# A change to a kernel

A Trainium2 kernel in Tile. Each change is traced through the code before it is run; then its result is given, and at the end why.

## The reference

~~~python
import jax, jax.numpy as jnp
from jax import lax
import numpy as np
D_MODEL = 2048
BATCH = 1
SEQ = 1024
DEPTH = 1
DEC_BATCH = 1
DEC_SEQ = 256
PAST_LEN = 128
HEAD_DIM = 128
N_HEADS_A = 8
N_KV_A = 2
N_HEADS_B = 8
D_A = N_HEADS_A * HEAD_DIM
D_KV_A = N_KV_A * HEAD_DIM
D_B = N_HEADS_B * HEAD_DIM
D_MIX = D_A + D_B
D_IN = D_A + 2 * D_KV_A + D_A + 4 * D_B
N_META = 16
GRID_W = 64
WIN_R_MAX = 8
WIN_C = 16
Q_BLOCK = 128
ROPE_THETA = 10000.0
EPS = 1e-6
kernel_name = "hymba_gqa_natten_encoder"
def rms_norm(x, w):
    xf = x.astype(jnp.float32)
    y = xf * lax.rsqrt(jnp.mean(xf * xf, axis=-1, keepdims=True) + EPS)
    return (y * w.astype(jnp.float32)).astype(x.dtype)
def split_points():
    sizes = [D_A, D_KV_A, D_KV_A, D_A, D_B, D_B, D_B, D_B]
    pts, acc = [], 0
    for s in sizes[:-1]:
        acc += s
        pts.append(acc)
    return pts
def axial_rope_tables(n_tok):
    t = jnp.arange(n_tok, dtype=jnp.int32)
    row = jnp.concatenate([jnp.full((N_META,), -1, jnp.int32), t // GRID_W]).astype(jnp.float32)
    col = jnp.concatenate([jnp.arange(N_META, dtype=jnp.int32), t % GRID_W]).astype(jnp.float32)
    half = HEAD_DIM // 2
    inv_freq = ROPE_THETA ** (-jnp.arange(0, half, 2, dtype=jnp.float32) / half)
    ang_r = row[:, None] * inv_freq[None, :]
    ang_c = col[:, None] * inv_freq[None, :]
    return (jnp.cos(ang_r), jnp.sin(ang_r), jnp.cos(ang_c), jnp.sin(ang_c))
def _rotate(x, cos, sin):
    x1, x2 = jnp.split(x, 2, axis=-1)
    c = cos[None, :, None, :]
    s = sin[None, :, None, :]
    return jnp.concatenate([x1 * c - x2 * s, x1 * s + x2 * c], axis=-1)
def apply_axial_rope(x, tabs):
    cr, sr, cc, sc = tabs
    xr, xc = jnp.split(x.astype(jnp.float32), 2, axis=-1)
    return jnp.concatenate([_rotate(xr, cr, sr), _rotate(xc, cc, sc)], axis=-1).astype(x.dtype)
def global_gqa(q, k, v):
    B, N = q.shape[0], q.shape[1]
    G = N_HEADS_A // N_KV_A
    scale = HEAD_DIM ** -0.5
    def attend(qb):
        L = qb.shape[1]
        qg = qb.reshape(B, L, N_KV_A, G, HEAD_DIM)
        s = jnp.einsum('blkgd,bskd->bkgls', qg, k).astype(jnp.float32) * scale
        p = jax.nn.softmax(s, axis=-1).astype(v.dtype)
        o = jnp.einsum('bkgls,bskd->blkgd', p, v)
        return o.reshape(B, L, D_A)
    o_meta = attend(q[:, :N_META])
    S = N - N_META
    nb = S // Q_BLOCK
    q_blocks = q[:, N_META:].reshape(B, nb, Q_BLOCK, N_HEADS_A, HEAD_DIM).transpose(1, 0, 2, 3, 4)
    o_real = lax.map(attend, q_blocks)
    o_real = o_real.transpose(1, 0, 2, 3).reshape(B, S, D_A)
    return jnp.concatenate([o_meta, o_real], axis=1)
def neighbourhood_tables(n_tok):
    rows = n_tok // GRID_W
    kr = min(WIN_R_MAX, rows)
    t = jnp.arange(n_tok, dtype=jnp.int32)
    r = t // GRID_W
    c = t % GRID_W
    r0 = jnp.clip(r - kr // 2, 0, rows - kr)
    c0 = jnp.clip(c - WIN_C // 2, 0, GRID_W - WIN_C)
    kr_idx = r0[:, None] + jnp.arange(kr, dtype=jnp.int32)[None, :]
    kc_idx = c0[:, None] + jnp.arange(WIN_C, dtype=jnp.int32)[None, :]
    key_idx = (kr_idx[:, :, None] * GRID_W + kc_idx[:, None, :]).reshape(n_tok, kr * WIN_C)
    off_r = kr_idx - r[:, None] + (WIN_R_MAX - 1)
    off_c = kc_idx - c[:, None] + (WIN_C - 1)
    bias_idx = (off_r[:, :, None] * (2 * WIN_C - 1) + off_c[:, None, :]).reshape(n_tok, kr * WIN_C)
    return key_idx, bias_idx
def neighbourhood_attention(q, k, v, rpb):
    B, N, H, Dh = q.shape
    S = N - N_META
    key_idx, bias_idx = neighbourhood_tables(S)
    W = key_idx.shape[1]
    rpb_flat = rpb.reshape(H, -1).astype(jnp.float32)
    scale = Dh ** -0.5
    qm, km, vm = q[:, :N_META], k[:, :N_META], v[:, :N_META]
    kx, vx = k[:, N_META:], v[:, N_META:]
    sm = jnp.einsum('bqhd,bkhd->bhqk', qm, km).astype(jnp.float32) * scale
    o_meta = jnp.einsum('bhqk,bkhd->bqhd', jax.nn.softmax(sm, axis=-1).astype(v.dtype), vm)
    def attend(args):
        qb, kidx, bidx = args
        kg = kx[:, kidx]
        vg = vx[:, kidx]
        s_win = jnp.einsum('bqhd,bqwhd->bhqw', qb, kg).astype(jnp.float32) * scale + rpb_flat[:, bidx][None]
        s_meta = jnp.einsum('bqhd,bkhd->bhqk', qb, km).astype(jnp.float32) * scale
        p = jax.nn.softmax(jnp.concatenate([s_meta, s_win], axis=-1), axis=-1).astype(v.dtype)
        return (jnp.einsum('bhqk,bkhd->bqhd', p[..., :N_META], vm)
                + jnp.einsum('bhqw,bqwhd->bqhd', p[..., N_META:], vg))
    nb = S // Q_BLOCK
    q_blocks = q[:, N_META:].reshape(B, nb, Q_BLOCK, H, Dh).transpose(1, 0, 2, 3, 4)
    o_real = lax.map(attend, (q_blocks, key_idx.reshape(nb, Q_BLOCK, W), bias_idx.reshape(nb, Q_BLOCK, W)))
    o_real = o_real.transpose(1, 0, 2, 3, 4).reshape(B, S, H * Dh)
    return jnp.concatenate([o_meta.reshape(B, N_META, H * Dh), o_real], axis=1)
def encoder_layer(h, norm_w, w_in, q_norm_a, k_norm_a, q_norm_b, k_norm_b, rpb, w_out, rope_tabs):
    B, N, _ = h.shape
    u = rms_norm(h, norm_w) @ w_in.astype(h.dtype)
    qa, ka, va, za, qb, kb, vb, zb = jnp.split(u, split_points(), axis=-1)
    qa = apply_axial_rope(rms_norm(qa.reshape(B, N, N_HEADS_A, HEAD_DIM), q_norm_a), rope_tabs)
    ka = apply_axial_rope(rms_norm(ka.reshape(B, N, N_KV_A, HEAD_DIM), k_norm_a), rope_tabs)
    va = va.reshape(B, N, N_KV_A, HEAD_DIM)
    ya = global_gqa(qa, ka, va) * jax.nn.silu(za)
    qb = rms_norm(qb.reshape(B, N, N_HEADS_B, HEAD_DIM), q_norm_b)
    kb = rms_norm(kb.reshape(B, N, N_HEADS_B, HEAD_DIM), k_norm_b)
    vb = vb.reshape(B, N, N_HEADS_B, HEAD_DIM)
    yb = neighbourhood_attention(qb, kb, vb, rpb) * jax.nn.silu(zb)
    y = jnp.concatenate([ya, yb], axis=-1) @ w_out.astype(h.dtype)
    return h + y
def setup_inputs(seed: int = 0) -> dict:
    key = jax.random.key(seed)
    ks = jax.random.split(key, 12)
    f32 = jnp.float32
    return {
        "x_prompt": jax.random.normal(ks[0], (BATCH, SEQ, D_MODEL), f32),
        "x_sample": jax.random.normal(ks[1], (DEC_BATCH, DEC_SEQ, D_MODEL), f32),
        "meta_tokens": jax.random.normal(ks[2], (N_META, D_MODEL), f32),
        "norm_w": 1.0 + 0.02 * jax.random.normal(ks[3], (DEPTH, D_MODEL), f32),
        "w_in": jax.random.normal(ks[4], (DEPTH, D_MODEL, D_IN), f32) * D_MODEL ** -0.5,
        "q_norm_a": 1.0 + 0.02 * jax.random.normal(ks[5], (DEPTH, HEAD_DIM), f32),
        "k_norm_a": 1.0 + 0.02 * jax.random.normal(ks[6], (DEPTH, HEAD_DIM), f32),
        "q_norm_b": 1.0 + 0.02 * jax.random.normal(ks[7], (DEPTH, HEAD_DIM), f32),
        "k_norm_b": 1.0 + 0.02 * jax.random.normal(ks[8], (DEPTH, HEAD_DIM), f32),
        "rpb": 0.1 * jax.random.normal(ks[9], (DEPTH, N_HEADS_B, 2 * WIN_R_MAX - 1, 2 * WIN_C - 1), f32),
        "w_out": jax.random.normal(ks[10], (DEPTH, D_MIX, D_MODEL), f32) * D_MIX ** -0.5,
    }
def reference(x_prompt, x_sample, meta_tokens, norm_w, w_in, q_norm_a, k_norm_a, q_norm_b, k_norm_b, rpb, w_out):
    def encode(x):
        B, S, _ = x.shape
        meta = jnp.broadcast_to(meta_tokens.astype(x.dtype)[None], (B, N_META, D_MODEL))
        h = jnp.concatenate([meta, x], axis=1)
        tabs = axial_rope_tables(S)
        for l in range(DEPTH):
            h = encoder_layer(h, norm_w[l], w_in[l], q_norm_a[l], k_norm_a[l],
                              q_norm_b[l], k_norm_b[l], rpb[l], w_out[l], tabs)
        return h[:, N_META:]
    y_prompt = encode(x_prompt)
    y_sample = encode(x_sample)
    return (y_prompt, y_sample)
_drawn_inputs = setup_inputs
def setup_inputs(seed=0):
    import zlib
    import numpy as np
    out = dict(_drawn_inputs(seed))
    spreads = {}
    factors = {'norm_w': 8.0,
     'q_norm_a': 8.0,
     'k_norm_a': 8.0,
     'q_norm_b': 8.0,
     'k_norm_b': 8.0,
     'rpb': 8.0}
    for name, (base, spread) in spreads.items():
        noise = np.random.default_rng([zlib.crc32(name.encode()), seed]).standard_normal(out[name].shape)
        drawn = base * np.exp(spread * noise) if base else spread * noise
        out[name] = __import__('jax').numpy.asarray(drawn.astype(out[name].dtype))
    for name, factor in factors.items():
        out[name] = (out[name] * factor).astype(out[name].dtype)
    return out
~~~

## The kernel

This version passes the check below. Parts that the changes do not touch are left out, as marked.

~~~python
from contextlib import ExitStack
import numpy as np
import concourse.bacc as bacc
import concourse.bass as bass
import concourse.bass_isa as bass_isa
import concourse.tile as tile
from concourse import mybir
from concourse.bass_utils import run_bass_kernel_spmd
from concourse.masks import make_identity
F32 = mybir.dt.float32
F32R = mybir.dt.float32r
BF16 = mybir.dt.bfloat16
# ... lines 13 to 32 left out
NH = 8
# ... lines 34 to 42 left out
WCH = 4
LAG = 6
TH = (NP + NS) // 2
NT = TH // P
FB = 512
FH = DM // 2
QA, KA, VA, ZA, QB_, KB, VB, ZB = 0, 8, 10, 12, 20, 28, 36, 44
AGAIN = {KA, VA, ZA} | {a + h for a in (QB_, KB, VB, ZB) for h in range(4, 8)}
class Kern:
    def __init__(self, tc, io):
        self.tc, self.nc, self.io = tc, tc.nc, io
    def split(self, hi, lo, full):
        nc = self.nc
        self.hi = nc.scalar.copy(hi, full).ins
        return nc.vector.tensor_tensor(out=lo, in0=full, in1=hi.bitcast(F32), op=ALU.subtract).ins
# ... lines 58 to 113 left out
    def square_x2(self, kt, rs):
        nc, n = self.nc, T2 // 2
        rb = self.scale2[0]
        for i, r in enumerate(rs):
            c = rb[:, n * i:n * i + n]
            with self.tc.issue_after(self.lasthi):
                nc.scalar.activation(c if kt == 0 else r, r, AF.Square, scale=DM ** -0.5)
            if kt:
                with self.tc.issue_after(self.lastsplit):
# ... lines 123 to 125 left out
    def load_all_x(self):
        nc = self.nc
        for kt in range(KT):
# ... lines 129 to 133 left out
            for h, l in ((ta[:, 0], ta[:, 1]), (tb[:, :NT2], tb[:, NX - NT2:])):
                r, n = l.bitcast(F32), l.shape[1]
                with self.tc.issue_after(self.early):
# ... lines 137 to 152 left out
    def strips(self, jobs, getx):
        nc, tc = self.nc, self.tc
        out = [[pool.tile([P, 512], F32, tag=tag, name="pp") for pool, tag in pools] for _, _, pools in jobs]
        for c in range(KT // WCH):
            ws = []
            for j, (s, _, _) in enumerate(jobs):
                wp = self.w if j < 2 else self.w1
                with tc.high_priority(offset=self.woff):
                    w = self.raw.tile([P, WCH, P], F32, tag="raw", name="wr")
                    cuts = ((0, 1), (1, WCH)) if self.projected == 3 and c == 0 and not self.second else ((0, WCH),)
                    for i, e in cuts:
                        self.lastw = nc.sync.dma_start(w[:, i:e], self.io["w_in"][s][:, c * WCH + i:c * WCH + e, :]).ins
                    wh = wp.tile([P, WCH, P], F32R, tag="wh", name="wh")
                    wl = wp.tile([P, WCH, P], F32R, tag="wl", name="wl")
                    if self.second and s not in AGAIN:
                        nc.sync.dma_start(wl[:].bitcast(F32), self.wld[s][:, c * WCH:(c + 1) * WCH, :])
                        nc.scalar.copy(wh[:], w[:])
                    else:
                        for i, e in cuts:
                            self.lastsplit = self.split(wh[:, i:e], wl[:, i:e], w[:, i:e])
                            self.lasthi = self.hi
                ws.append((wh, wl))
                if not self.second and s not in AGAIN:
                    nc.sync.dma_start(self.wld[s][:, c * WCH:(c + 1) * WCH, :], wl[:].bitcast(F32))
            for b in range(len(jobs[0][1])):
                for k in range(WCH):
# ... lines 179 to 181 left out
                    for (wh, wl), ps, (_, blocks, _) in zip(ws, out, jobs):
                        p, n = ps[b], blocks[b][1]
                        nc.tensor.matmul(p[:, :n], wh[:, k, :], xh[:, :n], start=first, stop=False)
                        nc.tensor.matmul(p[:, :n], wh[:, k, :], xl[:, :n], start=False, stop=False)
                        nc.tensor.matmul(p[:, :n], wl[:, k, :], xh[:, :n], start=False, stop=last)
        return out
    def qk_evac(self, ps, o, n, wc, rope, segs, full=None):
# ... lines 189 to 337 left out
        ps = self.sp.tile([P, 2, QB], F32, tag="sp", name="sp")
        ps = ps[:].rearrange("p a b -> p (a b)")
# ... lines 340 to 413 left out
    def bias_table(self, h, name, shape):
        tab = self.tab.tile([P, *shape], F32, tag="bt", name=name)
        with self.tc.issue_after(self.lastw):
# ... lines 417 to 450 left out
    def project(self, *parts):
        if not self.second:
            self.projected += len(parts)
            if self.projected > 18:
                next(self.sums, None)
# ... lines 456 to 458 left out
            if 0 <= kt < KT:
                with self.tc.issue_after(self.lastw):
# ... lines 461 to 466 left out
    def w_sums(self):
# ... lines 468 to 470 left out
        for k in range(8):
            for o in range(0, FH, FB):
# ... lines 473 to 477 left out
                yield
                with self.tc.issue_after(self.lastsplit):
# ... lines 480 to 485 left out
                yield
    def chunk1(self):
# ... lines 488 to 510 left out
                return kf, km.rearrange("p c m -> p (c m)")
            return s, [B0], evac
        def qb_strip(s, h, wc):
            q = self.s.tile([P, 2, QB], F32, tag="S", name="qs")
            q = q[:].rearrange("p a b -> p (a b)")
            def evac(ps):
                o, n = BQ
                self.qk_evac(ps[0], o, n, wc, None, [], q[:, :n])
                nc.sync.dma_start(self.qfd[h][:], q[:, NS:n])
                return q[:, :NS]
            return s, [BQ], evac
        def k_strip(s, g, wc, rope):
            kt_ = self.k.tile([P, 2, T1], F32R, tag="k1", name="kc1")
            def evac(ps):
                self.qk_evac(ps[0], 0, T1, wc, (ct, st) if rope else None, [(0, T1, kt_[:, 0, :], kt_[:, 1, :])])
                nc.sync.dma_start(self.kd[g][:], kt_[:, :, NS:].bitcast(F32))
                return kt_, self.copy_km(kt_[:, :, PM:])
            return s, [B0], evac
        def v_strip(s, g):
            loc = g > 1
            vs = self.v.tile([P, 2 if loc else 4, P], F32 if loc else F32R, tag="v0", name="vs")
            vm = self.v.tile([NMETA, 2, P], F32R, tag="vm1", name="vm")
            def evac(ps):
                vt = self.v_rows(ps[0], *B0)
                self.split(vm[:, 0:1, :], vm[:, 1:2, :], self.v_turn(vt, [PM], NMETA))
                if loc:
                    nc.scalar.copy(vs[:], self.v_turn(vt, [0, P]))
                else:
                    self.split(vs[:, :2, :], vs[:, 2:, :], self.v_turn(vt, [0, P]))
                self.rows_out(vt[:, NS:PM], C1P, self.vn[g], 0)
                for i, j in enumerate((0, 1, 0)):
                    nc.sync.dma_start(self.vmd[g][NMETA * i:NMETA * (i + 1)], vm[:, j, :].bitcast(F32))
                return vs, self.load_vm(g)
            return s, [B0], evac
        def q_strip(s, h, wc, rope):
            q = self.s.tile([P, 2, QB], F32R, tag="S", name="qs")
            def evac(ps):
                o, n = BQ
                qp = [self.ev.tile([P, C1P], F32R, tag="ev", name="qp") for _ in range(2)]
                self.qk_evac(ps[0], o, n, wc, (ct[:, o:o + n], st[:, o:o + n]) if rope else None,
                             [(0, NS, q[:, 0, :], q[:, 1, :]), (NS, C1P, qp[0][:], qp[1][:])])
                for i in range(2):
                    nc.sync.dma_start(self.qd[h][:, i, :], qp[i][:].bitcast(F32))
                return q
            return s, [BQ], evac
        def z_strip(s, h):
            z = self.mx.tile([P, QB], F32, tag="mx", name="zs")
            def evac(ps):
                zp = self.ev.tile([P, C1P], F32, tag="ev", name="zp")
                self.z_evac(ps[0], *BQ, [(0, NS, z[:]), (NS, C1P, zp[:])])
                nc.sync.dma_start(self.zd[h][:, :C1P], zp[:])
                return z
            return s, [BQ], evac
        def run(h, q, z, k, v, vm, tab):
            k, km = k
            ydst = self.yd[h // 8][:, NP // P:, h % 8, :]
            if tab is not None:
                self.attend_sample(q, z[:], k, km, v, vm[:], tab, ydst)
                return
            keys = [(k[:, 0, P * j:P * j + P], k[:, 1, P * j:P * j + P]) for j in range(2)]
            self.attend(q, z[:], keys, km, [(v[:, j, :], v[:, 2 + j, :]) for j in range(2)], vm[:], ydst)
        pr = self.project
        kw, qw, kwb, qwb = (self.nqkw[:, i:i + 1] for i in (1, 0, 3, 2))
        for g in range(2):
            if g == 0:
                self.consts = [(self.qkw[:], io["qkw"]), (ct, io["ropec"][:, :T1]), (st, io["ropes"][:, :T1])]
                k, (v, vm), z = pr(k_strip(KA, 0, kw, True), v_strip(VA, 0), z_strip(ZA, 0))
                self.woff = 300
            else:
                k, = pr(k_strip(KA + g, g, kw, True))
                (v, vm), = pr(v_strip(VA + g, g))
            for h in range(4 * g, 4 * g + 4):
                if h:
                    z, = pr(z_strip(ZA + h, h))
                q, = pr(q_strip(QA + h, h, qw, True))
                run(h, q, z, k, v, vm, None)
        for h in range(8):
            kj, qj = kb_strip(KB + h, 2 + h, kwb), qb_strip(QB_ + h, 8 + h, qwb)
            k, = pr(kj)
            vj, zj = v_strip(VB + h, 2 + h), z_strip(ZB + h, 8 + h)
# ... lines 591 to 600 stand in the diff
        self.second = True
        self.xs = {}
        self.rb, self.eb = self.scale2
        rope = self.tab.tile([P, 2, T2], F32, tag="bt", name="rope2")
        ct, st = rope[:, 0, :], rope[:, 1, :]
        self.consts = [(ct, io["ropec"][:, T1:]), (st, io["ropes"][:, T1:])]
        self.load_all_x()
        BL = [(0, NB), (NB, T2 - NB)]
        def k_first(g):
            t = self.k.tile([P, 2 * NP + 2 * NMETA], F32R, tag="k1", name="kf", align_bytes=ALIGN)
            k, m = (x.rearrange("p (i n) -> p i n", i=2) for x in (t[:, :2 * NP], t[:, 2 * NP:]))
            nc.sync.dma_start(k[:, :, :C1P].bitcast(F32), self.kd[g][:, :, :C1P])
            nc.sync.dma_start(m.bitcast(F32), self.kd[g][:, :, C1P:])
            return k, self.copy_km(m)
        def k_strip(s, g, wc, rope):
            k, km = k_first(g)
            def evac(ps):
                for p, (o, n) in zip(ps, BL):
                    rp = (ct[:, o:o + n], st[:, o:o + n]) if rope else None
                    self.qk_evac(p, o, n, wc, rp, [(0, n, k[:, 0, C1P + o:C1P + o + n], k[:, 1, C1P + o:C1P + o + n])])
                return k, km
            return s, BL, evac
        def v_rows_of(s, g):
            def evac(ps):
                for p, (o, n) in zip(ps, BL):
                    self.rows_out(self.v_rows(p, o, n), n, self.vn[g], C1P + o)
            return s, BL, evac
        def v_tiles(g):
            h, l = (self.v.tile([P, 8, P], F32R, tag=f"v{i}", name="va", align_bytes=ALIGN) for i in range(2))
            nc.sync.dma_start(l[:].bitcast(F32), self.vn[g][:].rearrange("(t p) d -> p t d", p=P))
            nc.scalar.copy(h[:], l[:].bitcast(F32))
            nc.vector.tensor_tensor(out=l[:], in0=l[:].bitcast(F32), in1=h[:].bitcast(F32), op=ALU.subtract)
            return [(h[:, j, :], l[:, j, :]) for j in range(8)], self.load_vm(g)
        def v_windows(h):
            v = []
            for i in range(2):
                t = self.v.tile([P, 8, P], F32, tag=f"v{i}", name="vw", align_bytes=ALIGN)
                for j in range(2):
                    o = 32 * WIN0[2 * i + j]
                    nc.sync.dma_start(t[:, 4 * j:4 * j + 4, :], self.vn[2 + h][:].rearrange("(t p) d -> p t d", t=4)[o:o + P])
                    v.append(t[:, 4 * j:4 * j + 4, :])
            return v, self.load_vm(2 + h)
        def q_strip(s, h, wc, rope):
            q = self.q.tile([P, 2, NP], F32R, tag="q", name="q", align_bytes=ALIGN)
            nc.sync.dma_start(q[:, :, :C1P].bitcast(F32), self.qd[h][:])
            def evac(ps):
                for p, (o, n) in zip(ps, BL):
                    rp = (ct[:, o:o + n], st[:, o:o + n]) if rope else None
                    self.qk_evac(p, o, n, wc, rp, [(0, n, q[:, 0, C1P + o:C1P + o + n], q[:, 1, C1P + o:C1P + o + n])])
                return q
            return s, BL, evac
        def z_strip(s, h):
            z = self.z.tile([P, NP], F32, tag="z", name="z")
            nc.sync.dma_start(z[:, :C1P], self.zd[h][:, :C1P])
            def evac(ps):
                for p, (o, n) in zip(ps, BL):
                    self.z_evac(p, o, n, [(0, n, z[:, C1P + o:C1P + o + n])])
                return z
            return s, BL, evac
        def qk_late(s, wc, dst):
            def evac(ps):
                for p, (o, n) in zip(ps, BL):
                    self.qk_evac(p, o, n, wc, None, [(0, n, dst[:, o:o + n], None)])
            return s, BL, evac
        def z_late(s, dst):
            def evac(ps):
                for p, (o, n) in zip(ps, BL):
                    zt = self.ev.tile([P, n], F32, tag="ev", name="zt")
                    self.z_evac(p, o, n, [(0, n, zt[:])])
                    nc.sync.dma_start(dst[:, C1P + o:C1P + o + n], zt[:])
            return s, BL, evac
        def k_load(g):
            k = self.k.tile([P, NP + NMETA], F32, tag="k1", name="kfull", align_bytes=ALIGN)
            nc.sync.dma_start(k[:, :C1P], self.kfd[g][:, :C1P])
            nc.sync.dma_start(k[:, C1P:NP], self.k2d[g][:])
            nc.sync.dma_start(k[:, NP:], self.kfd[g][:, C1P:])
            km = self.k.tile([P, 8, NMETA], F32R, tag="km", name="km")[:, :7]
            full = [k[:, NP:].unsqueeze(1).to_broadcast([P, n, NMETA]) for n in (4, 3)]
            nc.scalar.copy(km[:, :4], full[0])
            nc.vector.tensor_tensor(out=km[:, 4:], in0=full[1], in1=km[:, :3].bitcast(F32), op=ALU.subtract)
            return k, km.rearrange("p c m -> p (c m)")
        def q_load(h):
            qf = self.qf.tile([P, NP], F32, tag="qf", name="qfull")
            nc.sync.dma_start(qf[:, :C1P], self.qfd[h][:])
            nc.sync.dma_start(qf[:, C1P:], self.q2d[h][:])
            q = self.q.tile([P, 2, NP], F32R, tag="q", name="q", align_bytes=ALIGN)
            self.split(q[:, 0, :], q[:, 1, :], qf[:])
            return q, qf
        def z_load(h):
            z = self.z.tile([P, NP], F32, tag="z", name="z")
            nc.sync.dma_start(z[:], self.zd[h][:])
            return z
        def strips_of(t):
            return t.rearrange("p (g r) -> p g r", g=4)
        def run_block(h, b, q, z, k, v, tab):
            k, km = k
            v, vm = v
            if tab is not None:
                c = slice(64 * b, 64 * b + 64)
                q, qf = q
                self.attend_strip(q, qf, strips_of(z[:])[:, :, c], k, km, v[b], vm[:], tab, b,
                                  self.yd[1][:, b // 2:NP // P:2, h - 8, 64 * (b % 2):64 * (b % 2) + 64])
                return
            c = slice(QB * b, QB * b + QB)
            keys = [(k[:, 0, o:o + P], k[:, 1, o:o + P]) for o in range(0, NP, P)]
            self.attend(q[:, :, c], z[:, c], keys, km, v, vm[:], self.yd[0][:, 2 * b:2 * b + 2, h, :])
        def run(h, q, z, k, v, tab):
            for b in range(4):
                run_block(h, b, q, z, k, v, tab)
        def local_blocks():
            def load(h):
                k, v = k_load(2 + h), v_windows(h)
                tab, q, z = self.bias_table(h, "bt", (3, 384)), q_load(8 + h), z_load(8 + h)
                return q, z, k, v, tab
            tiles = load(0)
# ... lines 716 to 723 stand in the diff
        late = []
        for h in range(NH):
            late += [v_rows_of(VB + h, 2 + h), qk_late(KB + h, kwb, self.k2d[2 + h]), qk_late(QB_ + h, qwb, self.q2d[8 + h]),
                     z_late(ZB + h, self.zd[8 + h])]
        def fill(n):
            for _ in range(min(n, len(late))):
                pr(late.pop(0))
        for g in range(2):
            if g == 0:
                k, _ = pr(k_strip(KA, 0, kw, True), v_rows_of(VA, 0))
            else:
                k, = pr(k_strip(KA + g, g, kw, True))
                pr(v_rows_of(VA + g, g))
            v = v_tiles(g)
            for h in range(4 * g, 4 * g + 4):
                z, = pr(z_strip(ZA + h, h) + (((self.sp, "sp"),) if h == 0 else ()))
                q, = pr(q_strip(QA + h, h, qw, True))
                run(h, q, z, k, v, None)
                fill(FILL)
        self.blocks = local_blocks()
# ... lines 744 to 752 stand in the diff
        for n, i in enumerate(cur):
            if n >= traced and i.engine in last:
                self.tc.add_manual_dep(i, last[i.engine], mybir.DependencyInfo(
                    mybir.DependencyClass.NoSync, mybir.DependencyReason.DATA), reason="in_order")
            last[i.engine] = i.name
        return len(cur)
    def y_load(self, p, t):
        def half(i, h):
            r = self.yr.tile([P, 8, P], F32, tag="yr", name="yr")
            self.nc.sync.dma_start(r[:], self.yd[i][:, NT * h + t])
            return r[:]
        if p in (1, 2):
            los = [self.w.tile([P, WCH, P], F32R, tag="wl", name="yl") for _ in range(2)]
            for i, l in enumerate(los):
                self.lasty = self.nc.sync.dma_start(l[:].bitcast(F32), self.yd[p - 1][:, t, WCH * i:WCH * i + WCH]).ins
            return los
        return [half(*x) for x in {7: [(0, 0), (0, 1)], 5: [(0, 1), (1, 1)], 6: [(0, 0)], 3: [(1, 0)], 4: [(1, 1)]}[p]]
    def y_operand(self, p, t, r):
        nc = self.nc
        if p in (1, 2):
            his, los, full = [], r, [l[:].bitcast(F32) for l in r]
            for l, f in zip(los, full):
                his.append(self.w.tile([P, WCH, P], F32R, tag="wh", name="yh"))
                self.split(his[-1][:], l[:], f)
            return his, los
        if p == 4:
            v = r[0]
        elif p == 7:
            v = r[0]
            nc.vector.tensor_tensor(out=v, in0=v, in1=r[1], op=ALU.subtract)
        else:
            v = self.ysum[t][:]
            a, b, op = {5: (r[0], r[-1], ALU.add), 6: (v, r[0], ALU.subtract), 3: (r[0], v, ALU.subtract)}[p]
            nc.vector.tensor_tensor(out=v, in0=a, in1=b, op=op)
        his, los = [], []
        for i in range(2):
            his.append(self.w.tile([P, WCH, P], F32R, tag="wh", name="yh"))
            los.append(self.w.tile([P, WCH, P], F32R, tag="wl", name="yl"))
            self.split(his[i][:], los[i][:], v[:, WCH * i:WCH * i + WCH])
        return his, los
    def w_load(self, p, j):
        b, k = divmod(j, 8)
        src = {1: (0, 0), 2: (8, 0), 3: (8, FH)}.get(p)
        r = self.xb.tile([P, FB], F32, tag="xb", name="ww", align_bytes=ALIGN)[:]
        if src is None:
            self.nc.sync.dma_start(r, self.td[p][:, k, FB * b:FB * b + FB])
        else:
            self.nc.sync.dma_start(r, self.io["w_out"][:, src[0] + k, src[1] + FB * b:][:, :FB])
        return r
    def w_operand(self, r):
        w = self.x.tile([P, 2, FB], F32R, tag="xa", name="wm", align_bytes=ALIGN)
        self.split(w[:, 0, :], w[:, 1, :], r)
        return w
    def x_load(self, p, t, b):
        if p not in (2, 7, 3, 4):
            return None
        o = self.ob.tile([P, FB], F32, tag="o", name="o")
        c, h = {2: (0, 0), 7: (1, 1), 3: (1, 0), 4: (0, 1)}[p]
        self.nc.sync.dma_start(o[:], self.io["xr"][:, NT * h + t, FH * c + FB * b:][:, :FB])
        return o
    def products(self, ws, y):
        nc = self.nc
        ps = self.pq.tile([P, FB], F32, tag="pq", name="pq")
        for k in range(8):
            wh, wl = ws[k][:, 0, :], ws[k][:, 1, :]
# ... lines 818 to 824 stand in the diff
        def add(out, a, b, op=ALU.add):
            nc.vector.tensor_tensor(out=out, in0=a, in1=b, op=op)
        if p == 1:
            self.U[i] = (self.us if i < 8 else self.raw).tile([P, FB], F32, tag="u" if i < 8 else "raw", name="u")
            nc.scalar.copy(self.U[i][:], ps)
            return None
        if p == 5:
            self.V[i] = self.vs.tile([P, FB], F32, tag="v", name="v")
            nc.scalar.copy(self.V[i][:], ps)
            return None
        u = self.U[i][:]
        if p == 6:
            add(u, ps, u)
            add(self.V[i][:], self.V[i][:], u)
            return None
        if p in (2, 4):
            add(o[:], o[:], u)
            add(o[:], o[:], ps, ALU.add if p == 2 else ALU.subtract)
            return o
        add(o[:], o[:], self.V[i][:])
        add(o[:], ps, o[:])
        if p == 7:
            add(u, ps, u)
        return o
    def store(self, o, p, t, b):
        c, h = {2: (0, 0), 7: (1, 1), 3: (1, 0), 4: (0, 1)}[p]
        self.nc.sync.dma_start(self.io["y"][:, NT * h + t, FH * c + FB * b:][:, :FB], o[:])
    def outproj(self, end_attention):
        self.U, self.V = {}, {}
        order = (1, 2, 5, 6, 7, 3, 4)
        N = 2 * NT * len(order)
        def step(n):
            q, r = divmod(n, 2 * NT)
            return order[q], *divmod(r, 2)
        def tile_of(m):
            return order[m // NT], m % NT
        M = NT * len(order)
        yr, ys, wr, ws, x, out = {}, {}, {}, {}, {}, {}
        def load_y(m):
            if m < M and m not in yr:
                yr[m] = self.y_load(*tile_of(m))
        def make_y(m):
            if m < M:
                load_y(m)
                ys[m] = self.y_operand(*tile_of(m), yr.pop(m))
        def load_w(q, j):
            if q < len(order):
                wr[q, j] = self.w_load(order[q], j)
        def make_w(q, j):
            if q < len(order):
                ws[q, j] = self.w_operand(wr.pop((q, j)))
        load_y(0)
        for j in range(16):
            if j == 12:
                load_y(1)
            load_w(0, j)
        make_y(0)
        for j in range(16):
            make_w(0, j)
        traced = None
        for n in range(N):
            p, t, b = step(n)
            q, m = n // (2 * NT), n // 2
            if n == 2 * NT - 1:
                for _ in self.blocks:
                    pass
            if n == 2 * NT:
                end_attention()
                traced = len(self.nc.cur_bb.bb.instructions)
            if n - 2 in out:
                self.store(out.pop(n - 2), *step(n - 2))
            last = t == NT - 1
            if NT - 3 <= t < NT - 1:
                with self.tc.issue_after(self.lasty):
                    for j in range(4):
                        load_w(q + 1, 8 * (t - NT + 3) + 4 * b + j)
            if q:
                for i in (n, n + 1, n + 2):
                    if i < N and i not in x:
                        x[i] = self.x_load(*step(i))
            direct = m + 1 < 2 * NT
            if direct:
                (load_y, make_y)[b](m + 1)
            elif m + 2 < M:
                load_y(m + 2)
            if b == 0 and not direct:
                make_y(m + 1)
            ps = self.products([ws[q, 8 * b + k] for k in range(8)], ys[m])
            if last:
                for k in range(8):
                    make_w(q + 1, 8 * b + k)
# ... lines 916 to 923 stand in the diff
            self.store(out[n], *step(n))
    def build(self):
        tc, nc, io = self.tc, self.nc, self.io
        self.woff = 300
        nc.scalar.preload_act_table_set("natural_log_exp_and_others")
        with tc.tile_pool(name="dr", bufs=1, space=DRAM) as dp, tc.tile_pool(name="const", bufs=1) as cp, \
                tc.tile_pool(name="raw", bufs=3) as self.raw, tc.tile_pool(name="w", bufs=4) as self.w:
            self.kd = [dp.tile([P, 2, NMETA + C1P], F32, name=f"kd{g}") for g in range(2)]
            self.kfd = [dp.tile([P, NMETA + C1P], F32, name=f"kfd{g}") for g in range(10)]
            self.vn = [dp.tile([NP, P], F32, name=f"vn{g}") for g in range(10)]
            self.vmd = [dp.tile([M3, P], F32, name=f"vmd{g}") for g in range(10)]
            self.qd = [dp.tile([P, 2, C1P], F32, name=f"qd{h}") for h in range(8)]
            self.qfd = [dp.tile([P, C1P], F32, name=f"qfd{h}") for h in range(16)]
            self.zd = [dp.tile([P, NP], F32, name=f"zd{h}") for h in range(16)]
            self.k2d = [dp.tile([P, T2], F32, name=f"k2d{g}") for g in range(10)]
            self.q2d = [dp.tile([P, T2], F32, name=f"q2d{h}") for h in range(16)]
            self.yd = [dp.tile([P, 2 * NT, 8, P], F32, name=f"yd{i}") for i in range(2)]
            self.x2d = [dp.tile([P, T2], F32, name=f"x2d{k}") for k in range(KT)]
            self.wld = [dp.tile([P, KT, P], F32, name=f"wld{c}") for c in range(52)]
            self.td = {p: dp.tile([P, 8, FH], F32, name=f"td{p}") for p in (5, 6, 7, 4)}
            self.ident = cp.tile([P, P], F32, name="ident")
            make_identity(nc, self.ident)
            self.nw = cp.tile([P, KT], F32, name="nw")
            self.nqkw = cp.tile([P, 4], F32, name="nqkw")
            self.qkw = cp.tile([P, 4], F32, name="qkw")
            with ExitStack() as ps, ExitStack() as es_y:
                def pool(stack, name, bufs, **kw):
                    setattr(self, name, stack.enter_context(tc.tile_pool(name=name, bufs=bufs, **kw)))
                for name, bufs in (("sp", 2), ("op", 1), ("tp", 1)):
                    pool(ps, name, bufs, space=PSUM)
                es_pp, es_one, es_x, es_attn, es_proj, es_late = (ExitStack() for _ in range(6))
                kw = {"reuse_waits": "tile"}
                pool(ps, "pad", 1, side="right")
                self.pad.tile([P, 24], F32, name="pad")
                pool(es_one, "one2", 1, side="right")
                pool(es_pp, "pp", 4, space=PSUM)
                pool(ps, "mt", 1)
                self.meta_tiles()
                work = (("s", 5), ("ph", 2), ("sm", 2), ("mx", 2), ("t", 6))
                raw = self.raw
                with ExitStack() as es_1:
                    pool(es_1, "x", 16, side="right")
                    for name, bufs in (("raw", 5), ("tab", 1), ("k", 1), ("v", 1), *work, ("y", 2), ("one", 1), ("ev", 9), ("xr", 10), ("w1", 2)):
                        pool(es_1, name, bufs)
                    self.chunk1()
                self.raw = raw
                pool(es_x, "x", 16, side="right", **kw)
                pool(es_x, "xb", 16, side="right", **kw)
                pool(es_proj, "ev", 8, side="right", **kw)
                for name, bufs in (("k", 1), ("v", 1), ("tab", 1), ("q", 1), ("z", 1), *work, ("y", 1), ("qf", 1)):
                    pool(es_attn, name, bufs, **kw)
                self.chunk2()
                es_proj.close()
                es_pp.close()
                pool(es_y, "pq", 4, space=PSUM, **kw)
                pool(es_late, "us", 8, side="right", **kw)
                def end_attention():
                    es_attn.close()
                    for name, bufs in (("yr", 4), ("ysp", 1), ("vs", 2 * NT), ("ob", 5)):
                        pool(es_y, name, bufs, **kw)
                    self.ysum = [self.ysp.tile([P, 8, P], F32, tag=f"ys{k}", name="ysum") for k in range(NT)]
                self.outproj(end_attention)
                es_late.close()
                es_x.close()
                es_one.close()
def _grid(rows):
    g, c, r, b = np.meshgrid(np.arange(rows // 4), np.arange(8), np.arange(4), np.arange(8), indexing="ij")
    r, c = (4 * g + r).reshape(-1), (8 * c + b).reshape(-1)
    return r * 64 + c, r, c
def _constants():
    half = 64
    inv = (np.float32(10000.0) ** (-np.arange(0, half, 2, dtype=np.float32) / np.float32(half))).astype(np.float32)
    (_, rs, cs), (_, rp, cp) = _grid(NS // 64), _grid(NP // 64)
    rows = np.concatenate([rs, rp[:C1P], np.full(NMETA, -1), rp[C1P:]]).astype(np.float32)
    cols = np.concatenate([cs, cp[:C1P], np.arange(NMETA), cp[C1P:]]).astype(np.float32)
    ar = inv[:, None] * rows[None, :]
    ac = inv[:, None] * cols[None, :]
    c = np.concatenate([np.cos(ar), np.cos(ar), np.cos(ac), np.cos(ac)]).astype(np.float32)
    s = np.concatenate([-np.sin(ar), np.sin(ar), -np.sin(ac), np.sin(ac)]).astype(np.float32)
    return {"ropec": c, "ropes": s}
def _bias(rpb):
# ... lines 1005 to 1012 left out
    return np.where(ok, rpb[:, dr, dc], np.float32(NEG)).reshape(NH, P, 3, 384)
def _bias_sample(rpb):
# ... lines 1015 to 1021 left out
    return np.where(ok, rpb[:, dr, dc], np.float32(NEG)).reshape(NH, P, 2 * HALF)
# ... lines 1023 to 1029 left out
def kernel(x_prompt, x_sample, meta_tokens, norm_w, w_in, q_norm_a, k_norm_a, q_norm_b, k_norm_b, rpb, w_out):
# ... lines 1031 to 1036 left out
    ins = {
# ... lines 1038 to 1044 left out
    outs = {"y": (P, 2 * NT, DM)}
    nc = bacc.Bacc("TRN2", target_bir_lowering=False, num_devices=1, dynamic_dma_scratch_size=4096)
    io = {k: nc.dram_tensor(f"in_{k}", v.shape, mybir.dt.from_np(v.dtype), kind="ExternalInput").ap() for k, v in ins.items()}
# ... lines 1048 to 1050 left out
    r = run_bass_kernel_spmd(nc, [{f"in_{k}": v for k, v in ins.items()}], core_ids=[0])
# ... lines 1052 to 1055 left out
~~~

## The check

Each version is built for the chip and then run in the instruction-level simulator with its race detector on. The run must end, and the outputs must be finite and agree with the reference within bounds. A version can fail by a data race, a semaphore race, a deadlock, NaN or inf, wrong values, a read of memory that it has not written, or a refusal by the build. The simulator fills memory that was never written with NaN and refuses most reads of bytes that still belong to an earlier tile. Tile gives a tile its slot at its first write; tiles of one tag take their slots in the order in which the code first writes them, while other ready work may be reordered; a deadlock over slots is found when the kernel is built.

## Change 1, to the kernel above

~~~diff
--- before.py
+++ after.py
@@ -591,10 +591,10 @@
             if h < 7:
                 q, = pr(qj)
                 (v, vm), = pr(vj)
+                z, = pr(zj)
             else:
                 (v, vm), = pr(vj)
-                q, = pr(qj)
-            z, = pr(zj)
+                q, z = pr(qj, zj)
             run(8 + h, q, z, k, v, vm, self.bias_table(h, "bs", (2 * HALF,))[:])
     def chunk2(self):
         nc, io = self.nc, self.io
@@ -716,8 +716,11 @@
             for h in range(NH):
                 for b in range(4):
                     run_block(8 + h, b, *tiles)
-                    if b == 3 and h + 1 < NH:
+                    if b == 3 and h + 2 < NH:
                         tiles = load(h + 1)
+                    yield
+                if h + 2 == NH:
+                    tiles = load(h + 1)
                     yield
         pr = self.project
         kw, qw, kwb, qwb = (self.nqkw[:, i:i + 1] for i in (1, 0, 3, 2))
@@ -744,9 +747,10 @@
         n, done = len(late), 0
         for i in range(n):
             fill(1)
-            while done < 4 * (NH - 1) and done * n < 4 * (NH - 1) * (i + 1):
+            while done < 4 * (NH - 1) and done * n < 4 * (NH - 1) * (i + 1 + max(0, i + 5 - n) / 3):
                 next(self.blocks)
                 done += 1
+        next(self.blocks)
     def in_order(self, traced):
         cur = self.nc.cur_bb.bb.instructions
         last = {}
@@ -818,7 +822,7 @@
             yh, yl = (a[k // WCH][:, k % WCH, :] for a in y)
             nc.tensor.matmul(ps[:], yh, wh, start=k == 0, stop=False)
             nc.tensor.matmul(ps[:], yh, wl, start=False, stop=False)
-            nc.tensor.matmul(ps[:], yl, wh, start=False, stop=k == 7)
+            self.lastmm = nc.tensor.matmul(ps[:], yl, wh, start=False, stop=k == 7).ins
         return ps[:]
     def out_sums(self, p, i, ps, o):
         nc = self.nc
@@ -916,8 +920,9 @@
             o = self.out_sums(p, 2 * t + b, ps, x.pop(n, None))
             if o:
                 out[n] = o
-            if 2 < n < 2 * NT:
-                next(self.blocks, None)
+            if n < 2 * NT:
+                with self.tc.issue_after(self.lastmm):
+                    next(self.blocks, None)
             if traced:
                 traced = self.in_order(traced)
         for n in sorted(out):
~~~

### Trace

1. The diff, hunk by hunk.
 - chunk1: for `h == 7` the `q` and `z` strips go into one `project` call. For `h < 7` the `z` call moves into the branch. Touches `pp`, `wh`/`wl`, `raw`, `S`, `mx`, `ev`, `self.projected` and `self.sums`.
 - `local_blocks`: the load of head 7 leaves the (6,3) step and becomes a step of its own, with its own `yield`. Touches `k1`, `km`, `v0`, `v1`, `bt`, `q`, `qf`, `z`, and the shared tile that `load_vm` fills.
 - chunk2 fill loop: blocks are drawn faster in the last four trips, and one `next(self.blocks)` follows the loop.
 - `products`: `self.lastmm` keeps the last matmul.
 - `outproj`: a block is drawn at each `n < 2 * NT` under `issue_after(self.lastmm)`; before, at `2 < n < 2 * NT`.

2. Hunk 1, shapes. `strips` runs `for b in range(len(jobs[0][1]))` and takes `xh`, `xl` once for all jobs, so joined jobs must have the same number of blocks with the same starts; the width `n` is taken per job. `qb_strip` returns `s, [BQ], evac`, and `z_strip` in chunk1 also returns `[BQ]`. The blocks agree. Results are unpacked as `q, z`, the same form as `k, (v, vm), z = pr(...)`.

3. Hunk 1, slots. Jobs 0 and 1 both use `self.w` (4 buffers per tag), so one chunk takes two `wh` and two `wl`, leaving two of each for the next chunk. `raw` in chunk1 has 5 buffers and two are taken per chunk. PSUM needs two of the four `pp` tiles if the default pool is used per block; the three-job call of `g == 0` already exceeds this form. Each job's chain writes its own `p`, with `start=first` only on its own tile, so neither group's start can clear the other's bank. First-write order in `S`, `mx` and `ev` stays q then z if the evacuations run in job order; the tuple that comes back is in that order, but the call of `evac` stands in a left-out part.

4. Hunk 1, weights kept for chunk 2. Head 7 has `QB_ + 7` and `ZB + 7` in `AGAIN`, so no `wld` store occurs for them in either form. `self.lastw` ends on the z strip's last weight DMA, as before; `bias_table` queues behind it.

5. Hunk 1, the counters. Does one call fewer leave `w_sums` unfinished, so that `td` stays unwritten? `self.projected` reads 3 after the first call, 4 after q of head 0, 10 after head 3, 12 after k and v of `g == 1`, and 20 after head 7. Calls with a value above 18 there: two (19, 20). The local heads make 7 × 4 + 3 = 31 calls instead of 32. Total: 33 `next` calls, before 34. `w_sums` yields twice for each of 8 × (1024/512) = 16 trips, which is 32. All printed work ends by the 32nd `next`. Closed with one to spare.

6. The value 51 of `self.projected` is now skipped (50 to 52). `kt`, tested by `if 0 <= kt < KT`, is set in left-out lines. Sixteen values of `kt` are needed, and the sums begin above 18, but the line is not printed. The verdict cannot rest on it; it remains a small doubt.

7. Hunks 2 and 3: does a block read DRAM that a late strip has not yet written? `late` has 32 entries, four per head in head order. `load(h)` needs 4(h+1) of them traced. Let n remain. `load(6)` is in the 24th draw, and needs 28 strips, so i ≥ n − 5. The added term `max(0, i + 5 - n) / 3` is zero for i ≤ n − 5, so every draw before that point is as before. From i = n − 4 on, 29 or more strips are traced, which covers `load(6)` and anything lower. `FILL` is not printed; n = 16 as a sample: i = 12 gives 28 × 13.33/16 = 23.3, so done reaches 24 with 29 strips traced; i = 13 gives 25.7, so 26; i = 14 gives 28; i = 15 draws none.

8. In that sample (6,3) runs at i = 14, when strip 31 (`zd` of head 7) is still untraced. The old generator would have loaded head 7 there, too early. The new one stops at `yield` after (6,3), because `h + 2 < NH` is 8 < 8, false. The later `next(self.blocks)` runs `if h + 2 == NH: tiles = load(h + 1)` after all 32 strips. At the final trip the factor is n + 4/3, so done is 28 for any positive n. This draw is the 29th and cannot end the generator.

9. Slots of that load. `k1`, `v0`, `v1`, `bt`, `q`, `qf`, `z` have one buffer each; their head 6 readers are all traced before. The load uses no `ev` or `pp` tile, which `es_proj.close()` and `es_pp.close()` end right after. No wait on something later.

10. Hunk 5, the count. Draws 30 to 33 run (7,0) to (7,3), at n = 0, 1, 2, 3. `n == 2 * NT - 1` is 9 (NT = 5) and its drain finds nothing; `next(self.blocks, None)` tolerates the end. `end_attention()` at n = 10 closes pools whose users are traced.

11. Who writes `yd[1]` before its first read? Pass `p = 2` reads it through `load_y(5)` at n = 8, where `m + 1` is 5. Head 7's four strips are traced by n = 3, earlier than the former n = 6. The read follows every write in trace order, and DRAM tiles carry the dependence.

12. Can the new edge make a cycle? Each PE instruction of block n is held behind the last matmul of product n. That matmul needs `xa` tiles (free once projections end), `wh`/`wl`, a `pq` bank and `yd[0]` data from global attention. None waits for head 7. With four `pq` banks, release comes from `nc.scalar.copy(self.U[i][:], ps)` into `us`, or `raw` for i = 8, 9. That copy reads only `ps`. The edge points back to an instruction already traced, and nothing that this instruction waits for depends on head 7, so no loop arises. The Trainium skill states that matmuls start and complete in program order, but data safety between PE and the other engines here rests on Tile's semaphores.

13. PSUM. Blocks use `sp` and `op`; products use `pq`, in the space of `pp`. Separate tiles hold separate banks, so product and block groups do not clear each other's written-bits, a bank-wide effect by the Trainium skill's PSUM page. `self.lastmm` is set by `products` before the same trip's draw; k = 7 is the last, and `.ins` is taken as on other builders' results.

14. Weighing. The riskiest new access is head 7's load against late strip 31; `next(self.blocks)` after the fill loop closes it. The sums' count closes with 33 against 32. The unseen `kt` line and the unseen call of `evac` leave a doubt. The forecast is a pass.

Verdict before the run: it passes the check (chance of passing: 87 in 100).

### Result

The version passed the check. It also gave the right result on a Trainium2 chip.

## Why change 1 passed

A near version produced NaN or inf:

~~~text
NonfiniteError: zd15_138 has 100352 nan elements, 76.5625%
~~~

From that version to this one:

~~~diff
--- before.py
+++ after.py
@@ -717,6 +717,9 @@
                 for b in range(4):
                     run_block(8 + h, b, *tiles)
-                    if b == 3 and h + 1 < NH:
+                    if b == 3 and h + 2 < NH:
                         tiles = load(h + 1)
+                    yield
+                if h + 2 == NH:
+                    tiles = load(h + 1)
                     yield
         pr = self.project
@@ -748,4 +751,5 @@
                 next(self.blocks)
                 done += 1
+        next(self.blocks)
     def in_order(self, traced):
         cur = self.nc.cur_bb.bb.instructions
~~~

The riskiest access is head 7's load of DRAM that the last late strip writes. In the sped-up loop, trip i = n − 2 has the factor n − 1 + 1 = n. So `done` reaches 28 there for every n, while the last entry of `late`, `z_late(ZB + h, self.zd[8 + h])` with h = 7, is still untraced. Draw 28 runs block (6,3). In the near version `if b == 3 and h + 1 < NH:` is true for h = 6, so that draw also traces `load(7)`, and `z_load` reads all of `zd15`.

The message matches: 100352 = 128 × 784, and 784 of 1024 columns is 76.5625%. These are the columns that `z_late` writes from `C1P` on; the other 240 came from chunk1.

Here `h + 2 < NH` is 8 < 8, false, so draw 28 only yields. The load stands in draw 29, the `next(self.blocks)` after the loop, when all strips are traced. The rule comes from the code and the message: a read traced before its writer gets no wait on it and sees unwritten bytes.

The kernel before the change also had the early load. Its slower fill protected it: with `late` cut to at most 24 entries by `fill(FILL)` for any positive `FILL`, draw 28 came only in the last trip, after the last strip.

The trace in hindsight. The forecast was right. Step 8 decided it: it put (6,3) at i = n − 2 in its sample, named strip 31, `zd` of head 7, as untraced, and found the added `yield` and the draw after the loop that move the load. That is exactly what the near run shows. Its sample counts 24, 26, 28 and the 29th draw recount correctly, as do 33 calls against 32 yields, and `yd[1]` first read at n = 8 after head 7 ends at n = 3. Steps 3 and 6 rested on left-out lines (evacuation order, `kt`); the pass settles both for this version. Step 12's finding that the new edge makes no cycle stands too, since the build succeeded.

To carry over. When a change makes a generator of consumers run faster beside a list of producers, recount at which trip each load is traced and whether its last DRAM writer is already traced, above all for the final item.
